# A change to a kernel

A Trainium2 kernel in raw Bass. Each change is traced through the code before it is run; then its result is given, and at the end why.

## The inputs

From the reference program:

~~~python
D_MODEL = 1024
BATCH = 1
SEQ = 512
DEPTH = 1
HEAD_DIM = 64
N_BRANCHES = 4
BRANCH_WIDTH = D_MODEL // 4
A_HEADS = BRANCH_WIDTH // HEAD_DIM
A_PATTERNS = ((128, 1), (512, 4), (2048, 16))
A_BLOCK = 128
B_HEADS = BRANCH_WIDTH // HEAD_DIM
B_LATENT = D_MODEL // 16
IDX_HEADS = 8
IDX_DIM = 32
TOPK_MAX = 256
TOPK_DIV = 4
Q_BLOCK = 128
C_HEADS = 4
C_KEY_DIM = 32
C_VAL_DIM = BRANCH_WIDTH // C_HEADS
C_GATE_RANK = 16
C_GATE_TAU = 16.0
C_CHUNK = 64
D_HEADS = 4
D_HEAD_SIZE = BRANCH_WIDTH // D_HEADS
D_DECAY_RANK = 16
D_ICLR_RANK = 16
D_GATE_RANK = 32
D_GN_EPS = 64e-5
D_IN_WIDTH = 3 * BRANCH_WIDTH + D_DECAY_RANK + D_ICLR_RANK + D_GATE_RANK
RPB_BUCKETS = 32
RPB_MAX_DIST = 2048
RPB_HEADS = A_HEADS + B_HEADS
MOE_GROUPS = 4
MOE_PER_GROUP = 8
MOE_EXPERTS = MOE_GROUPS * MOE_PER_GROUP
MOE_TOPK = 2
MOE_HIDDEN = 256
DN_ALPHA = (2 * DEPTH) ** 0.25
DN_BETA = (8 * DEPTH) ** -0.25
LN_EPS = 1e-5
IN_WIDTH = sum(w for _, w in IN_SPLITS)
DEPTH_2 = 2
GRID_W = 64
def setup_inputs(seed=0):
    out = dict(first_inputs(seed))
    for name, value in second_inputs(seed + 1).items():
        if name != "x":
            out[name + "_2"] = value
    return out
def setup_inputs(seed=0):
    import zlib
    import numpy as np
    out = dict(_drawn_inputs(seed))
    spreads = {}
    factors = {'b_kv_gain': 3.473,
     'c_norm_gain': 3.212,
     'd_w2': 3.517,
     'd_a0': 3.596,
     'd_k_k': 8.0,
     'd_k_a': 3.297,
     'd_gn_w': 4.162,
     'd_gn_b': 8.0,
     'router_g_bias': 6.278,
     'router_e_bias': 6.493,
     'norm_mem_g_2': 8.0,
     'ret_norm_g_2': 6.73,
     'pool_scale_2': 4.256,
     'na_q_norm_g_2': 8.0,
     'na_k_norm_g_2': 8.0,
     'na_rpb_2': 56.615,
     'mem_q_norm_g_2': 8.0,
     'mem_k_norm_g_2': 8.0,
     'norm_ffn_g_2': 2.965}
    for name, (base, spread) in spreads.items():
        noise = np.random.default_rng([zlib.crc32(name.encode()), seed]).standard_normal(out[name].shape)
        drawn = base * np.exp(spread * noise) if base else spread * noise
        out[name] = __import__('jax').numpy.asarray(drawn.astype(out[name].dtype))
    for name, factor in factors.items():
        out[name] = (out[name] * factor).astype(out[name].dtype)
    return out
~~~

## The kernel

This version passes the check below. Parts that the changes do not touch are left out, as marked.

~~~python
import math
from contextlib import ExitStack, contextmanager
import numpy as np
import concourse.bass as bass
from concourse import mybir
F32 = mybir.dt.float32
F32R = mybir.dt.float32r
ALU = mybir.AluOpType
ACT = mybir.ActivationFunctionType
AX = mybir.AxisListType
SEQ, D, FF, LAYERS, EXPERTS = 512, 1024, 2816, 2, 32
KT = D // 128
CHUNK = 2048
SLOTS = 2
# ... lines 15 to 17 left out
STRIP = 896
# ... lines 19 to 24 left out
ROWS = 128
OVERFLOW = 2 * SEQ // (ROWS + 1)
BLOCKS = EXPERTS + OVERFLOW
# ... lines 28 to 53 left out
        self.engine, self.sem, self.n = engine, sem, 0
# ... lines 55 to 58 left out
class Stream:
    def __init__(self, nc, ctx, dram):
        self.dram = dram
        self.raw = ctx.enter_context(nc.sbuf_tensor("w_raw", [128, SLOTS, CHUNK], F32))
# ... lines 63 to 89 left out
    def divide(self, pool):
        for c in range(self.n_split, self.to_split):
# ... lines 92 to 98 left out
            pool.tensor_tensor(self.lo[:, s, :], self.raw[:, s, :], self.hi[:, s, :].bitcast(F32),
                               ALU.subtract).then_inc(self.split, 1)
        self.n_split = self.to_split
    def round(self, act, c):
# ... lines 103 to 106 left out
        act.activation(self.hi[:, s, :], self.raw[:, s, :], ACT.Copy).then_inc(self.rounded, 1)
    def subtract(self, engine, upto=None):
        upto = self.to_split if upto is None else upto
        for c in range(self.n_split, upto):
            s = c % SLOTS
            engine.wait_ge(self.rounded, self.turn + (c + 1))
            engine.tensor_tensor(self.lo[:, s, :], self.raw[:, s, :], self.hi[:, s, :].bitcast(F32),
                                 ALU.subtract).then_inc(self.split, 1)
# ... lines 115 to 144 left out
class EarlyGates:
    def __init__(self, k, nc, ctx, first_chunk, tiles, banks, out):
        self.k, self.first, self.tiles, self.banks, self.out = k, first_chunk, tiles, banks, out
        self.loaded = [ctx.enter_context(nc.semaphore(f"gate_w_loaded{s}")) for s in range(2)]
        self.x_in = ctx.enter_context(nc.semaphore("gate_x_in"))
        self.made = ctx.enter_context(nc.semaphore("gate_made"))
        self.copied = ctx.enter_context(nc.semaphore("gate_copied"))
        self.stored = [ctx.enter_context(nc.semaphore(f"gate_stored{s}")) for s in range(2)]
        self.blocks = self.n_copied = self.n_stored = 0
    def load(self, sp, chunk):
        sp.dma_start(self.k.ws.raw[:, chunk % 2, :], self.k.ws.dram[self.first + chunk, :, :]).then_inc(
# ... lines 156 to 176 left out
    def copy(self, act, n):
        for j in range(self.n_copied, self.n_copied + n):
            act.wait_ge(self.made, j + 1)
            if j >= 2:
                act.wait_ge(self.stored[j % 2], 16 * (j // 2))
            act.activation(self.rows[:, j % 2, :], self.k.bank[self.banks[j]][:, :], ACT.Copy).then_inc(self.copied, 1)
        self.n_copied += n
    def move(self, sp, n):
        for j in range(self.n_stored, self.n_stored + n):
            sp.wait_ge(self.copied, j + 1)
            sp.dma_start(self.out[j, :, :], self.rows[:, j % 2, :]).then_inc(self.stored[j % 2], 16)
# ... lines 188 to 200 left out
def stage(k, *names, drained=False):
    nc = k.nc
    with ExitStack() as ctx:
        sems = [ctx.enter_context(nc.semaphore(n)) for n in names]
        with nc.Block(no_gpsimd_drain=not drained) as block:
            yield (block, *sems)
        for s in sems:
            nc.sync.sem_clear(s)
        nc.all_engine_barrier()
# ... lines 210 to 222 left out
def split_start(k):
    names = ("zeroed", "consts_in", "x_in", "rounded_x", "split_x")
    def scalar(act, zeroed, consts_in, x_in, rounded_x, split_x):
# ... lines 226 to 228 left out
        for t in range(KT):
            act.activation(k.xh[:, t, :], k.res[:, t, :], ACT.Copy).then_inc(rounded_x, 1)
# ... lines 231 to 241 left out
    def vector(dve, zeroed, consts_in, x_in, rounded_x, split_x):
# ... lines 243 to 249 left out
        for t in range(KT):
            dve.wait_ge(rounded_x, t + 1)
            dve.tensor_tensor(k.xl[:, t, :], k.res[:, t, :], k.xh[:, t, :].bitcast(F32), ALU.subtract).then_inc(
# ... lines 253 to 326 left out
def norm_programs(k, src, gain, bias, eps, mean, buffers, hi=None, lo=None, out=None, n=SEQ, loads=()):
# ... lines 328 to 349 left out
    def scalar(act, summed, mean_ready, centred, squared, square_used, log_ready, rstd_ready, scaled,
# ... lines 351 to 358 left out
        act.activation(rstd, k.bank[1][:, 0:n], ACT.Ln, scale=1.0 / D, bias=eps).then_inc(log_ready, 1)
# ... lines 360 to 368 left out
    def vector(dve, summed, mean_ready, centred, squared, square_used, log_ready, rstd_ready, scaled,
               rounded, tile_done, order, loads_in):
        if mean:
            dve.wait_ge(summed, 1)
            dve.tensor_scalar(mu, k.bank[0][:, 0:n], 1.0 / D, None, ALU.mult).then_inc(mean_ready, 1)
            dve.wait_ge(mean_ready, 1)
            for t in range(KT):
                dve.tensor_tensor(cent[:, t, :], src[:, t, :], mu, ALU.subtract).then_inc(centred, 1)
# ... lines 377 to 401 left out
def scale_programs(k, gain, buffer, loads=()):
# ... lines 403 to 419 left out
    def vector(dve, scaled, rounded, tile_done, loads_in):
        for i in range(KT + 1):
# ... lines 422 to 429 left out
            dve.scalar_tensor_tensor(k.xl[:, t, :], buffer[:, t % 3, :], gain(t), k.xh[:, t, :].bitcast(F32), ALU.mult,
                                     ALU.subtract).then_inc(tile_done, 1)
# ... lines 432 to 442 left out
def merge(k, scale_residual, x_dram=None, early=(), early_dram=None, eps=None):
    ws = k.ws
    late = [u for u in range(4 * KT) if u not in early]
    with memory(k, yh=("r", KT, SEQ), yl=("r", KT, SEQ), mh=("r", KT, SEQ), ml=("r", KT, SEQ), sig=(2, SEQ),
# ... lines 447 to 451 left out
        with stage(k, "gate_ready", "sigmoid_ready", "branch_ready", "banks_free", "branch_rounded", "merge_order",
# ... lines 453 to 488 left out
            def _(act):
# ... lines 490 to 496 left out
                for t in range(KT):
                    act.activation(yh[:, t, :], k.yb[:, t, :], ACT.Copy).then_inc(rounded, 1)
# ... lines 499 to 514 left out
            def _(dve):
# ... lines 516 to 518 left out
                for t in range(KT):
                    dve.wait_ge(rounded, t + 1)
                    dve.tensor_tensor(yl[:, t, :], k.yb[:, t, :], yh[:, t, :].bitcast(F32), ALU.subtract).then_inc(
                        branch_split, 1)
                for dt in range(KT):
# ... lines 524 to 535 left out
                    dve.tensor_tensor(ml[:, dt, :], part[:, 0, :], mh[:, dt, :].bitcast(F32), ALU.subtract).then_inc(
# ... lines 537 to 547 left out
def product_programs(k, tiles_in, hi, lo, scale_residual, eps, sq, banks):
    names = ("product_ready", "product_added", "squared", "square_used", "summed", "log_ready", "rstd_ready")
    ws = k.ws
    bank, sum_bank = [k.bank[b] for b in banks[0:2]], k.bank[banks[2]]
# ... lines 552 to 568 left out
    def scalar(act, product_ready, product_added, squared, square_used, summed, log_ready, rstd_ready):
# ... lines 570 to 576 left out
        act.activation(k.rstd, sum_bank[:, :], ACT.Ln, scale=1.0 / D, bias=eps).then_inc(log_ready, 1)
# ... lines 578 to 610 left out
def attention(k, units, outs, probt, strip_loads=(), gates=None, kept=None):
# ... lines 612 to 615 left out
    with memory(k, att_p=(6, SEQ), att_s=(6, 4)) as (prob, small), \
# ... lines 617 to 637 left out
        def _(pe):
            for s in range(steps + 3):
# ... lines 640 to 653 left out
                if 0 <= s - 2 < steps:
                    for v in (2 * s - 4, 2 * s - 3):
                        pe.wait_ge(probs_ready, v + 1)
                        if v >= 2:
                            pe.wait_ge(turned_copied, v - 1)
# ... lines 659 to 661 left out
                        last.then_inc(turned, 1)
                w = s - 3
                if w >= 0:
                    pe.wait_ge(turned_copied, 2 * w + 2)
# ... lines 666 to 679 left out
        def _(act):
            if kept:
                act.preload_act_table_set("natural_log_exp_and_others")
                for p in range(2):
                    act.activation(kept["work"][:, p, :], kept["rows"][p], ACT.Square).then_inc(kept_squared, 1)
            for s in range(steps + 4):
# ... lines 686 to 698 left out
                if 0 <= s - 2 < steps:
                    for v in (2 * s - 4, 2 * s - 3):
                        n = units[v]["n"]
                        act.wait_ge(turned, v + 1)
                        if s >= 4:
                            act.wait_ge(unit_done, s - 3)
                        act.activation(probt[:, v % 4, 0:n], turn_bank(v)[:, 0:n], ACT.Copy).then_inc(turned_copied, 1)
                w = s - 4
                if w >= 0 and w % 4 == 3:
                    act.wait_ge(unit_done, w + 1)
                    act.activation(outs[w // 4], out_bank(w // 4)[:, :], ACT.Copy).then_inc(out_copied, 1)
# ... lines 710 to 712 left out
        def _(dve):
            step = Order(dve, order)
            for s in range(steps + 1):
# ... lines 716 to 719 left out
                    step(dve.tensor_tensor(y, y, kept["work"][:, p, :], ALU.mult))
                    step(dve.scalar_tensor_tensor(y, y, kept["gain"](p), kept["gate"](p), ALU.mult, ALU.mult))
                if s < steps:
                    for i in (2 * s, 2 * s + 1):
# ... lines 724 to 726 left out
                        if i >= 6:
                            dve.wait_ge(turned, i - 5)
# ... lines 729 to 768 left out
def head_norm(k, jobs, gates=None):
# ... lines 770 to 812 left out
def turn(k, jobs):
    with stage(k, "turned", "turned_copied") as (block, turned, turned_copied):
        @block.tensor
        def _(pe):
            for i, (_, srcs) in enumerate(jobs):
                if i >= 2:
                    pe.wait_ge(turned_copied, i - 1)
                for j, s in enumerate(srcs):
                    last = pe.transpose(k.bank[i % 2][:, 128 * j:128 * j + 128], s, const(k, "ident"))
                last.then_inc(turned, 1)
        @block.vector
        def _(dve):
            for i, (out, srcs) in enumerate(jobs):
                dve.wait_ge(turned, i + 1)
                dve.tensor_copy(out, k.bank[i % 2][:, 0:128 * len(srcs)]).then_inc(turned_copied, 1)
# ... lines 828 to 942 left out
def mixer_c(k, pj, cv):
# ... lines 944 to 946 left out
    with memory(k, cum=(SEQ,), dec=(8,), e_tmp=(SEQ,), qd=(SEQ,), ki=(SEQ,), ku=(SEQ,), kut=(4, 128), att=(4, 4, 128),
                st=(8, 256)) as (cum, dec, tmp, qd, ki, ku, kut, att, st):
        with stage(k, "gate_ready", "abs_ready", "exp_ready", "log_ready", "cum_ready", "decays_ready",
# ... lines 950 to 973 left out
            def _(dve):
# ... lines 975 to 987 left out
                dve.tensor_tensor(chunked(tmp[:, :]), last, chunked(cum[:, :]), ALU.subtract).then_inc(cum_ready, 1)
# ... lines 989 to 996 left out
        with stage(k, "att_ready", "att_masked", "update_ready", "silu_ready", "states_ready", "out_ready",
# ... lines 998 to 1031 left out
            def _(dve):
# ... lines 1033 to 1042 left out
                mask = const(k, "gla_mask").rearrange("p (a t) -> p a t", a=1).to_broadcast([128, 4, 128])
# ... lines 1044 to 1058 left out
def mixer_d(k, pj, av, cv):
# ... lines 1060 to 1065 left out
    lg, cw, ic, ga = wk[0:2], wk[2:4], wk[4:6], wk[6:8]
    kk, bonus = rs[0:2], rs[2:4]
    at, bt = rs[4:6], rs[6:8]
# ... lines 1069 to 1073 left out
    with memory(k, tl=(SEQ,), zs=(2, 4)) as (tl, zs):
# ... lines 1075 to 1092 left out
        with stage(k, "inner_ready", "low_ready", "sigmoids_ready", "gates_copied", "vector_order") as (
                block, inner_ready, low_ready, sigmoids_ready, gates_copied, order):
            @block.scalar
            def _(act):
                act.activation(tl[0:16, :], low[0:16, :], ACT.Tanh).then_inc(inner_ready, 1)
                act.activation(tl[32:48, :], low[32:48, :], ACT.Copy).then_inc(inner_ready, 1)
                act.activation(tl[64:96, :], low[64:96, :], ACT.Sigmoid).then_inc(inner_ready, 1)
                act.wait_ge(low_ready, 6)
                for p in range(2):
                    act.activation(lg[p], k.bank[p][:, :], ACT.Sigmoid, bias=p1("w0", p)).then_inc(sigmoids_ready, 1)
# ... lines 1103 to 1131 left out
        with stage(k, "squared", "summed", "norm_ready", "exponent_ready", "exps_ready", "exps_used",
# ... lines 1133 to 1148 left out
            def _(act):
# ... lines 1150 to 1155 left out
                for p in range(2):
# ... lines 1157 to 1159 left out
                    act.activation(e_a, lg[p], ACT.Exp).then_inc(exps_ready, 1)
# ... lines 1161 to 1164 left out
            def _(dve):
# ... lines 1166 to 1174 left out
                for p in range(2):
# ... lines 1176 to 1181 left out
                    dve.tensor_tensor(c, c, mid, ALU.subtract).then_inc(exponent_ready, 1)
                    dve.wait_ge(exponent_ready, 3 * p + 2)
                    dve.tensor_tensor(lg[p], cw[p], lg[p], ALU.subtract).then_inc(exponent_ready, 1)
# ... lines 1185 to 1225 left out
def delta_chunks(k, at, bt, kt, rt, vt, btt, ktt, zs, free):
    SETS, LAG = 15, 3
    four = lambda ap: ap.rearrange("p (h t) -> p h t", h=4)
    wide = lambda name, n: const(k, name).rearrange("p (a t) -> p a t", a=1).to_broadcast([128, n, 128])
# ... lines 1230 to 1237 left out
    before = lambda c, n: SETS * (c // 2) + n
# ... lines 1239 to 1416 left out
def moe(k, gain1, bias1, gain2, bias2):
# ... lines 1418 to 1420 left out
    assert ws.n_loaded == c0 and ws.n_split == c0 and ws.blocks == 16 * c0
    ws.skipped, ws.limit = EARLY_CHUNKS + EXPERTS * MOE_CHUNKS, None
    ws.plan(0)
    ws.to_load = c0 + SLOTS
    ident, ones, up, numbers = const(k, "ident"), const(k, "ones"), const(k, "up"), const(k, "count")
    route_bias = k.mats1[:, 512:548]
# ... lines 1427 to 1450 stand in the diff
                             (nrm[:, 0:2, :], nrm[:, 0:3, :], nrm[:, 3, :], nrm[:, 4, :], nrm[:, 5:13, :]),
                             out=k.res)[1]
        flat = lambda t, a: t[:, 4 * a:4 * a + 4, :].rearrange("p a n -> p (a n)")
        g_raw = [ws.raw[:, 0, :], ws.raw[:, 1, :], raw[:, 0, :], raw[:, 1, :]]
# ... lines 1455 to 1460 stand in the diff
        scattered = [scattered0, scattered1]
        picked_in = [picked_in0, picked_in1, picked_in2, picked_in3]
        x_rows = [work[:, D * s:D * s + D] for s in range(3)]
        y_rows = [work[:, D * s:D * s + D] for s in (3, 4)]
        small = [work[:, 5 * D + 256 * s:5 * D + 256 * s + 256] for s in range(6)]
        silu, mid, hid = small[0:2], small[2:4], small[4:6]
        first_y = [raw[:, 2, 0:D], raw[:, 2, D:2 * D], x_rows[0], x_rows[1]]
        second_y = [raw[:, 0, 0:D], raw[:, 0, D:2 * D], raw[:, 1, 0:D], raw[:, 1, D:2 * D]]
        row_hot = [work[:, 3 * D + 128 * n:3 * D + 128 * n + 128] for n in range(8)]
        block_hot = [work[:, 4 * D + BLOCKS * n:4 * D + BLOCKS * n + BLOCKS] for n in range(8)]
        squares = [work[:, D * n:D * n + D].rearrange("p (t n) -> p t n", n=128) for n in (2, 3)]
# ... lines 1472 to 1474 left out
        def _(sp):
# ... lines 1476 to 1479 left out
            def load_g(b):
                for part in range(2):
                    c = 2 * b + part
                    if c >= 4:
                        sp.wait_ge(g_split, c - 3)
                    sp.dma_start(g_raw[c % 4], weights(b, part)).then_inc(g_loaded[c % 4], 16)
            def load_d(b):
                if b >= 3:
                    sp.wait_ge(y_ready, 2 * b - 4)
                elif b:
                    sp.wait_ge(rows_turned, 8)
                sp.dma_start(d_raw[b % 3], weights(b, 2)).then_inc(d_loaded[b % 3], 16)
            sp.dma_start(router[:, :, :], k.dram["router"]).then_inc(router_in, 16)
# ... lines 1493 to 1495 left out
            for q in range(4):
                sp.wait_ge(rows_out, 2 * q + 2)
                sp.dma_start(k.rows_dram[128 * q:128 * q + 128, :], xtm[:, q, :]).then_inc(rows_stored, 16)
# ... lines 1499 to 1504 left out
            overflow = [sp.value_load(extra[0:1, b:b + 1], min_val=0, max_val=EXPERTS - 1) for b in range(OVERFLOW)]
            for b in range(EXPERTS, BLOCKS):
                load_g(b)
                load_d(b)
            sp.wait_ge(g_split, 2 * BLOCKS)
            ws.load(sp)
            for s in range(2):
                sp.wait_ge(scattered[s], 16 * ((BLOCKS + 1 - s) // 2))
# ... lines 1513 to 1521 left out
        def _(pool):
            def gather(b):
                if b < 3:
                    if b == 0:
                        pool.wait_ge(x_cleared, 1)
# ... lines 1527 to 1530 left out
                pool.indirect_dma_start(x_rows[b % 3], None, k.rows_dram,
                                        bass.IndirectOffsetOnAxis(ids[:, 0, b:b + 1], 0), bounds_check=SEQ - 1,
                                        oob_is_err=False).then_inc(gathered[b % 3], 16)
            def scatter(b):
                pool.wait_ge(y_low, b + 1)
                pool.wait_ge(y_high, b + 1)
                pool.indirect_dma_start(k.picked_dram, bass.IndirectOffsetOnAxis(ids[:, 1, b:b + 1], 0),
                                        y_rows[b % 2], None, bounds_check=2 * SEQ - 1,
                                        oob_is_err=False).then_inc(scattered[b % 2], 16)
# ... lines 1540 to 1547 left out
        def _(pe):
            norm["tensor_start"](pe, *norm_sems)
            pe.wait_ge(router_in, 16)
            for t in range(KT):
                norm["tensor"](pe, t, *norm_sems)
                for q in range(4):
                    last = pe.matmul(k.bank[4 + q][:, 0:36], k.res[:, t, tile(q)], router[:, t, :], start=t == 0,
# ... lines 1555 to 1563 left out
            for q in range(4):
                for r in range(q):
                    pe.matmul(k.bank[0][:, 32 * q:32 * q + 32], ones, mask[:, r, :], start=r == 0, stop=False)
                pe.matmul(k.bank[0][:, 32 * q:32 * q + 32], up, mask[:, q, :], start=q == 0, stop=True)
            for q in range(4):
                last = pe.matmul(k.bank[1][:, 0:32], ones, mask[:, q, :], start=q == 0, stop=q == 3)
            last.then_inc(ranks_ready, 1)
            pe.wait_ge(places_ready, 2)
            for n in range(8):
                last = pe.matmul(k.bank[4][:, 0:BLOCKS], row_hot[n], block_hot[n], start=n == 0, stop=n == 7)
            last.then_inc(slots_ready, 1)
            def gate_up(b):
                out = k.bank[b % 2][:, :]
                for t in range(KT):
                    c = 2 * b + t // 4
                    if t % 4 == 0:
                        pe.wait_ge(g_split, c + 1)
                        pe.wait_ge(x_split, c + 1)
                    hi, lo = (g[c % 4][:, 512 * (t % 4):512 * (t % 4) + 512] for g in (g_hi, g_lo))
                    xh, xl = gh[:, b % 2, tile(t)], gl[:, b % 2, tile(t)]
# ... lines 1584 to 1586 left out
                    if t == 3:
                        last.then_inc(g_used, 1)
                last.then_inc(hidden_ready, 1)
            def turn_rows(b):
                pe.wait_ge(gathered[b % 3], 16 * (b // 3 + 1))
                for half in range(2):
                    for t in range(4):
                        last = pe.transpose(k.bank[2 + half][:, tile(t)], x_rows[b % 3][:, tile(4 * half + t)], ident)
                    last.then_inc(x_turned, 1)
            def down(b):
                pe.wait_ge(turned_copied, b + 1)
                pe.wait_ge(d_loaded[b % 3], 16 * (b // 3 + 1))
# ... lines 1599 to 1606 stand in the diff
                    last.then_inc(y_ready, 1)
            def turn_hidden(b):
                pe.wait_ge(mixed, b + 1)
                for u in range(2):
                    last = pe.transpose(k.bank[6][:, tile(u)], mid[b % 2][:, tile(u)], ident)
                last.then_inc(turned, 1)
            turn_rows(0)
            for b in range(BLOCKS):
                gate_up(b)
                if b + 1 < BLOCKS:
# ... lines 1617 to 1620 left out
            down(BLOCKS - 1)
# ... lines 1622 to 1628 left out
            for q in range(4):
                pe.wait_ge(normed, q + 1)
                if q == 0:
                    pe.wait_ge(y_low, BLOCKS)
                    pe.wait_ge(y_high, BLOCKS)
                for t in range(KT):
                    last = pe.transpose(k.bank[2 * q + t // 4][:, tile(t % 4)], xtm[:, q, tile(t)], ident)
# ... lines 1636 to 1641 left out
        def _(act):
            def rounds(c):
                act.wait_ge(g_loaded[c % 4], 16 * (c // 4 + 1))
                if c >= 4:
                    if c % 2:
                        act.wait_ge(hidden_ready, (c - 4) // 2 + 1)
                    else:
                        act.wait_ge(g_used, (c - 4) // 2 + 1)
                act.activation(g_hi[c % 4], g_raw[c % 4], ACT.Copy).then_inc(g_rounded, 1)
            def rows_back(n):
                act.wait_ge(rows_turned, n + 1)
                act.activation(xtm[:, n // 2, halves[n % 2]], k.bank[2 + n % 2][:, :], ACT.Copy).then_inc(rows_out, 1)
            def round_rows(b):
                for half in range(2):
                    act.wait_ge(x_turned, 2 * b + half + 1)
# ... lines 1657 to 1662 stand in the diff
                    act.wait_ge(scattered[b % 2], 16 * (b // 2))
                act.activation(y_rows[b % 2][:, 0:SEQ], k.bank[4][:, :], ACT.Copy).then_inc(y_low, 1)
            rounds(0)
            rounds(1)
            norm["scalar"](act, *norm_sems)
            for n in range(3):
                rows_back(n)
            act.wait_ge(best_ready, 1)
            act.activation(m[:, :, 4:8], lg[:, :, 0:4], ACT.Exp).then_inc(exp_ready, 1)
# ... lines 1672 to 1676 left out
            rounds(3)
            round_rows(0)
            for b in range(BLOCKS):
                act.wait_ge(hidden_ready, b + 1)
                act.activation(silu[b % 2], k.bank[b % 2][:, 0:256], ACT.Silu).then_inc(silu_ready, 1)
                if b + 1 < BLOCKS:
# ... lines 1683 to 1691 stand in the diff
                for t in range(4):
                    last = act.activation(k.res[:, t, tile(q)], k.bank[2 * q][:, tile(t)], ACT.Identity, scale=gain2(t),
                                          bias=bias2(t))
                last.then_inc(res_ready, 1)
                act.wait_ge(res_ready, q + 1)
                act.wait_ge(res_ready2, q + 1)
# ... lines 1698 to 1701 left out
            for q in range(4):
                mean, rstd, shift = moments[:, q, 0:1], moments[:, q, 2:3], moments[:, q, 3:4]
                act.wait_ge(summed_y, q + 1)
                act.activation(rstd, moments[:, q, 1:2], ACT.Ln, bias=k.eps[:, 4:5]).then_inc(rstd_done, 1)
# ... lines 1706 to 1708 left out
                act.activation(shift, mean, ACT.Copy, scale=rstd).then_inc(rstd_done, 1)
                act.wait_ge(rstd_done, 4 * q + 3)
                act.activation(shift, shift, ACT.Copy, scale=-1.0).then_inc(rstd_done, 1)
                act.wait_ge(rstd_done, 4 * q + 4)
                act.activation(xtm[:, q, :], xtm[:, q, :], ACT.Identity, scale=rstd, bias=shift).then_inc(normed, 1)
# ... lines 1714 to 1717 left out
            act.activation(k.rstd, k.bank[0][:, :], ACT.Ln, scale=1.0 / D, bias=k.eps[:, 1:2]).then_inc(log_ready, 1)
# ... lines 1719 to 1721 left out
        def _(dve):
            norm["vector"](dve, *norm_sems)
            dve.wait_ge(norm_sems[norm_names.index("tile_done")], KT)
            dve.memset(work[:, 0:3 * D], 0.0).then_inc(x_cleared, 1)
            step = Order(dve, order)
            bc = lambda ap, n: ap.to_broadcast([128, 4, n])
            hots = [hot[:, 0, :, :], hot[:, 1, :, :]]
            dve.wait_ge(logits_ready, 1)
            for q in range(4):
                step(dve.tensor_tensor(lg[:, q, :], k.bank[4 + q][:, 0:36], route_bias, ALU.add))
            step(dve.tensor_reduce(m[:, :, 0:1], lg[:, :, 0:4], AX.X, ALU.max))
            step(dve.tensor_tensor(pick[:, :, :], lg[:, :, 0:4], bc(m[:, :, 0:1], 4), ALU.is_equal))
            dve.tensor_tensor(lg[:, :, 0:4], lg[:, :, 0:4], bc(m[:, :, 0:1], 4), ALU.subtract).then_inc(best_ready, 1)
            step(dve.tensor_tensor(pick[:, :, :], pick[:, :, :], four("rank8")[:, :, 0:4], ALU.mult))
            step(dve.tensor_reduce(m[:, :, 1:2], pick[:, :, :], AX.X, ALU.max))
            step(dve.tensor_tensor(pick[:, :, :], pick[:, :, :], bc(m[:, :, 1:2], 4), ALU.is_equal))
# ... lines 1738 to 1740 left out
            spread = pick[:, :, :].rearrange("p q (g a) -> p (q g) a", a=1).to_broadcast([128, 16, 8])
# ... lines 1742 to 1755 left out
            dve.tensor_tensor(mask[:, :, :], hots[0], hots[1], ALU.add).then_inc(mask_ready, 1)
            dve.tensor_tensor(m[:, :, 3:4], m[:, :, 1:2], m[:, :, 0:1], ALU.subtract).then_inc(best_ready, 1)
# ... lines 1758 to 1793 left out
            step(dve.tensor_tensor(ob, ob, ex, ALU.subtract))
# ... lines 1795 to 1798 left out
            dve.tensor_tensor(work[:, 3 * D:4 * D].rearrange("p (b e) -> p b e", e=128), first(128), spread8(row, 128),
                              ALU.is_equal).then_inc(places_ready, 1)
            held = work[:, 4 * D:4 * D + 8 * BLOCKS].rearrange("p (b e) -> p b e", e=BLOCKS)
            step(dve.tensor_tensor(held, first(BLOCKS), spread8(blk, BLOCKS), ALU.is_equal))
            dve.tensor_tensor(held, held, spread8(const(k, "ids"), BLOCKS), ALU.mult).then_inc(places_ready, 1)
            dve.wait_ge(slots_ready, 1)
            step(dve.tensor_scalar(slot[:, 0, :], k.bank[4][:, 0:BLOCKS], float(NOWHERE), None, ALU.add))
            step(dve.tensor_copy(ids[:, 1, :], slot[:, 0, :]))
            step(dve.tensor_scalar(slot[:, 1, :], slot[:, 0, :], float(SEQ), -float(SEQ), ALU.is_ge, ALU.mult))
            step(dve.tensor_tensor(slot[:, 1, :], slot[:, 1, :], slot[:, 0, :], ALU.add))
            dve.tensor_copy(ids[:, 0, :], slot[:, 1, :]).then_inc(ids_ready, 1)
            def split(c):
                dve.wait_ge(g_rounded, c + 1)
                dve.tensor_tensor(g_lo[c % 4], g_raw[c % 4], g_hi[c % 4].bitcast(F32), ALU.subtract).then_inc(
                    g_split, 1)
            def split_rows(b):
                for half in range(2):
                    dve.wait_ge(x_rounded, 2 * b + half + 1)
                    dve.tensor_tensor(gl[:, b % 2, halves[half]], k.bank[2 + half][:, :],
                                      gh[:, b % 2, halves[half]].bitcast(F32), ALU.subtract).then_inc(x_split, 1)
            def y_out_high(b):
                dve.wait_ge(y_ready, 2 * b + 2)
                if b >= 2:
                    dve.wait_ge(scattered[b % 2], 16 * (b // 2))
                dve.tensor_copy(y_rows[b % 2][:, SEQ:D], k.bank[5][:, :]).then_inc(y_high, 1)
# ... lines 1824 to 1827 left out
            split(3)
            for b in range(BLOCKS):
                dve.wait_ge(silu_ready, b + 1)
                dve.tensor_tensor(mid[b % 2], silu[b % 2], k.bank[b % 2][:, 256:512], ALU.mult).then_inc(mixed, 1)
                if b + 1 < BLOCKS:
                    split_rows(b + 1)
                if b + 2 < BLOCKS:
# ... lines 1835 to 1844 stand in the diff
                for t in range(4, KT):
                    last = dve.tensor_scalar(k.res[:, t, tile(q)], k.bank[2 * q + 1][:, tile(t - 4)], gain2(t), bias2(t),
                                             ALU.mult, ALU.add)
                last.then_inc(res_ready2, 1)
            for q in range(4):
                x = xtm[:, q, :]
# ... lines 1851 to 1853 left out
                for half in range(2):
                    step(dve.bn_stats(stats[:, q, 6 * half:6 * half + 6], xtm[:, q, halves[half]]))
                dve.bn_aggr(moments[:, q, 0:2], stats[:, q, :]).then_inc(summed_y, 1)
# ... lines 1857 to 1859 left out
def prepare(k, i, par, eps, pj, rv, nv, mk, mv, work, lgam, bias_dram):
# ... lines 1861 to 1867 left out
    at = 2 * SEQ + 2 * STRIP
    sq, r = k.yb[:, 0:2, :], k.yb[:, 2:4, :]
    cos, sin, turned = (k.yb[:, j, :] for j in (4, 5, 6))
# ... lines 1871 to 1876 left out
    decays = decay_strips(k, pj, work)
    with memory(k, made=(2, 512), tab=(60,), region=(4 * n_pad,), memh=("r", KT, 256),
                meml=("r", KT, 256)) as (made, tab, region, memh, meml):
        scaled = work[:, 0:3 * SEQ].rearrange("p (a n) -> p a n", n=SEQ)
# ... lines 1881 to 1884 left out
        with stage(k, "mats_in", "mem_in", "tables_in", "strips_in", "share_in", "tab_in", "sel_in0", "sel_in1",
# ... lines 1886 to 1903 left out
            def _(sp):
# ... lines 1905 to 1912 left out
                sp.dma_start(work[:, 0:2 * STRIP], tables[:, 2 * SEQ:at]).then_inc(strips_in, 16)
# ... lines 1914 to 1993 left out
            def _(act):
# ... lines 1995 to 1999 left out
                act.activation(work[:, :], region[:, 0:2048], ACT.Square).then_inc(mem_squared, 1)
                for j in range(T2_TILES):
# ... lines 2002 to 2011 left out
                    if j == 1:
                        act.wait_ge(mem_summed, 1)
                        act.activation(mem_rstd, k.bank[7][:, 0:256], ACT.Ln, scale=1.0 / D, bias=eps).then_inc(
# ... lines 2015 to 2033 left out
                    if j == 7:
                        act.dma_start(share, tables[:, at:at + 2 * SEQ].rearrange("p (a n) -> p a n", n=SEQ)).then_inc(
# ... lines 2036 to 2059 left out
                for stored in bias_stored:
                    act.wait_ge(stored, 64)
            @block.vector
            def _(dve):
# ... lines 2064 to 2069 left out
                def decay(h):
                    d = decays[h]
                    step(dve.tensor_scalar(d, work[:, STRIP:2 * STRIP], lgam[:, 2, 4 + h:5 + h], None, ALU.mult))
                    dve.scalar_tensor_tensor(d, work[:, 0:STRIP], lgam[:, 2, h:h + 1], d, ALU.mult, ALU.add).then_inc(
                        powers_ready, 1)
                def memory_low(t):
                    dve.wait_ge(mem_rounded, t + 1)
                    dve.scalar_tensor_tensor(meml[:, t, :], memt[:, t, :], par("mem", t), memh[:, t, :].bitcast(F32),
                                             ALU.mult, ALU.subtract).then_inc(mem_split, 1)
                def rotation(t):
# ... lines 2080 to 2084 left out
                    dve.tensor_tensor(turned, k.bank[4 + t % 2][:, :], sin, ALU.mult).then_inc(rotated_read, 1)
# ... lines 2086 to 2092 left out
                def pool_sums(p):
# ... lines 2094 to 2104 left out
                    dve.tensor_tensor(sums[:, p, 0:SEQ], sums[:, p, 0:SEQ], pv, ALU.subtract).then_inc(pool_ready, 1)
# ... lines 2106 to 2166 left out
def retention(k, pj, rv, decays, loads):
    with memory(k, wsc=(2, 4, SEQ)) as wsc:
        with stage(k, "scores_ready", "scores_used", "out_ready", "out_copied", "silu_done", "loads_in") as (
# ... lines 2170 to 2201 left out
            def _(dve):
                for u in range(16):
                    t, half = divmod(u, 2)
# ... lines 2205 to 2212 left out
                for p in range(2):
                    dve.wait_ge(out_ready, 4 * p + 4)
                    for half in range(2):
                        rows = slice(64 * half, 64 * half + 64)
                        dve.tensor_copy(k.yb[rows, p, :], k.bank[4 + 2 * p + half][rows, :]).then_inc(out_copied, 1)
def grid_bias_loads(bias, bias_dram):
    out = []
    for half in range(2):
# ... lines 2221 to 2255 left out
def feed_forward(k, gain, eps, next_params):
    ws = k.ws
    nf = FF // 128
    with memory(k, fh=("r", nf, SEQ), fl=("r", nf, SEQ), work=(3, SEQ)) as (fh, fl, work):
# ... lines 2260 to 2263 left out
        with stage(k, "act_ready", "lin_ready", "silu_ready", "pair_read", "halved", "vector_order", "params_in", *norm_names,
# ... lines 2265 to 2299 left out
            def _(dve):
                norm["vector"](dve, *norm_sems)
                step = Order(dve, order)
                for j in range(nf):
# ... lines 2304 to 2307 left out
                    dve.wait_ge(pair_read, j + 1)
                    step(dve.tensor_copy(fh[:, j, :], mid[:, 0, :]))
                    dve.tensor_tensor(fl[:, j, :], mid[:, 0, :], fh[:, j, :].bitcast(F32), ALU.subtract).then_inc(
                        halved, 1)
                    dve.wait_ge(halved, j + 1)
                product["vector"](dve, *product_sems)
def store_out(k, c0):
    ws = k.ws
    end = c0 + LAYERS * LAYER_CHUNKS
    with stage(k, "spare0", "spare1", "spare2", "spare3", "spare4", "spare5", "stored") as (block, _, _, _, _, _, _, stored):
        @block.sync
        def _(sp):
            sp.dma_start(k.dram["outT"], k.res[:, :, :]).then_inc(stored, 16)
            sp.wait_ge(stored, 16)
            for c in (end + 1, end + 2):
                sp.wait_ge(ws.loaded[c % SLOTS], 16 * (c // SLOTS + 1))
def build(nc, dram):
    with ExitStack() as ctx:
        k = Kernel(nc, dram)
        k.bank = [ctx.enter_context(nc.psum_tensor(f"bank{b}", [128, 512], F32)) for b in range(8)]
        k.ws = Stream(nc, ctx, dram["weights"])
        k.xh, k.xl, k.res, k.consts, k.par1, k.par2, k.mats1, k.mats2, k.eps = ctx.enter_context(memory(
            k, xh=("r", KT, SEQ), xl=("r", KT, SEQ), res=(KT, SEQ), consts=(CONSTS,), par1=(P1_COLS,),
            par2=(P2_COLS,), mats1=(548,), mats2=(256,), eps=(5,)))
        k.bias_once = nc.dram_tensor("distance_bias_once", (8, 1024), F32, kind="Internal").ap()
        bias_dram = nc.dram_tensor("distance_bias", (8, 128, 1024), F32, kind="Internal").ap()
        k.rows_dram = nc.dram_tensor("token_rows", (SEQ, D), F32, kind="Internal").ap()
        k.picked_dram = nc.dram_tensor("picked_rows", (2 * SEQ, D), F32, kind="Internal").ap()
        grid_dram = nc.dram_tensor("grid_bias", (60, 4096), F32, kind="Internal").ap()
        gate_dram = nc.dram_tensor("early_gates", (len(EARLY), 128, SEQ), F32, kind="Internal").ap()
        gate_sems = ctx.enter_context(ExitStack())
        k.gates = EarlyGates(k, nc, gate_sems, PROJECT_CHUNKS, len(EARLY),
                             [7 if 7 <= j < 10 else 6 + j % 2 for j in range(len(EARLY))], gate_dram)
# ... lines 2341 to 2358 left out
        ctx.enter_context(halves_of_weights(k))
# ... lines 2360 to 2466 left out
def layer_tables():
    half = 32
# ... lines 2469 to 2493 left out
def device_arrays(v):
# ... lines 2495 to 2525 left out
    router = np.concatenate([v["router_g"][0], v["router_e"][0]], axis=1)
# ... lines 2527 to 2558 left out
~~~

## The check

Each version is built for the chip and then run in the instruction-level simulator with its race detector on. The run must end, and the outputs must be finite and agree with the reference within bounds. A version can fail by a data race, a semaphore race, a deadlock, NaN or inf, wrong values, a read of memory that it has not written, or a refusal by the build. The simulator fills memory that was never written with NaN and refuses most reads of bytes that still belong to an earlier tile. The race detector takes semaphore waits and drains, with what follows from them, as order. Queue order serves between TensorE's matmuls and transposes, except in the row-tile case below; on another engine it does not order a compute instruction's write after an earlier compute instruction's read, whatever the distance. It also counts as data races, when nothing orders them, two engines on one PSUM bank and 32-partition quadrant, reads included; two matmuls from different row tiles of one tiling mode into one bank and quadrant; and two Pool instructions in which different Q7 cores both read or both write the same 16 partitions, the cores being counted from each operand's start partition. A wait on an engine's compute instruction covers its earlier compute instructions. Most reads of SBUF or PSUM bytes last written under another tensor's name are refused, padding included.

## Change 1, to the kernel above

~~~diff
--- before.py
+++ after.py
@@ -1427,24 +1427,25 @@
     four = lambda name: const(k, name).rearrange("p (q e) -> p q e", q=4)
     norm_names = norm_programs(k, k.res, gain1, bias1, k.eps[:, 0:1], True, (None,) * 5, out=k.res)[0]
     with memory(k, raw=(3, CHUNK), work=(13 * SEQ,), gh=("r", 2, KT * ROWS), gl=("r", 2, KT * ROWS), xtm=(4, D),
-                router=(KT, 36), lg=(4, 36), pick=(4, 4), m=(4, 8), le=(4, 32), wide=(4, 32), hot=(2, 4, 32),
-                gates=(2, 4), mask=(4, 32), rank=(4, 32), per=(4, 32), cmp=(OVERFLOW, 32), at=(6, 8),
-                slot=(2, BLOCKS), stats=(4, 12), moments=(4, 4), ids=("i", 2, BLOCKS), extra=("i", 8)) as (
-            raw, work, gh, gl, xtm, router, lg, pick, m, le, wide, hot, gates, mask, rank, per, cmp, at, slot,
-            stats, moments, ids, extra), \
+                router=(KT, 36), lg=(4, 36), pick=(4, 4), m=(4, 8),
+                gates=(2, 4), cmp=(OVERFLOW, 32), at=(6, 8), slot=(2, BLOCKS), stats=(4, 12), moments=(4, 4),
+                ids=("i", 2, BLOCKS), extra=("i", 8), d_hi=("r", 2, SEQ), d_lo=("r", 2, SEQ), hid_hi=("r", 256),
+                hid_lo=("r", 256)) as (
+            raw, work, gh, gl, xtm, router, lg, pick, m, gates, cmp, at, slot, stats, moments, ids, extra, d_hi, d_lo,
+            hid_hi, hid_lo), \
             stage(k, "router_in", "logits_ready", "exp_ready", "best_ready", "rows_turned", "rows_out", "rows_stored",
                   "mask_ready", "ranks_ready", "places_ready", "slots_ready", "ids_ready", "vector_order",
                   "g_loaded0", "g_loaded1", "g_loaded2", "g_loaded3", "d_loaded0", "d_loaded1", "d_loaded2",
                   "g_rounded", "g_split", "g_used", "x_cleared", "gathered0", "gathered1", "gathered2",
                   "x_turned", "x_rounded", "x_split", "hidden_ready", "silu_ready", "mixed", "turned",
-                  "turned_copied", "y_ready", "y_low", "y_high", "scattered0", "scattered1", "picked_in0", "picked_in1", "picked_in2", "picked_in3", "summed_y",
+                  "turned_copied", "hidden_rounded", "hidden_split", "d_rounded", "d_split", "y_ready", "y_low", "y_high", "scattered0", "scattered1", "picked_in0", "picked_in1", "picked_in2", "picked_in3", "summed_y",
                   "rstd_done", "normed", "back_turned", "res_ready", "res_ready2", "tail_square_used", "tail_log_ready", "squared_rows", "params_in", *norm_names, drained=True) as (
                 block, router_in, logits_ready, exp_ready, best_ready, rows_turned, rows_out, rows_stored,
                 mask_ready, ranks_ready, places_ready, slots_ready, ids_ready, order,
                 g_loaded0, g_loaded1, g_loaded2, g_loaded3, d_loaded0, d_loaded1, d_loaded2,
                 g_rounded, g_split, g_used, x_cleared, gathered0, gathered1, gathered2,
                 x_turned, x_rounded, x_split, hidden_ready, silu_ready, mixed, turned,
-                turned_copied, y_ready, y_low, y_high, scattered0, scattered1, picked_in0, picked_in1, picked_in2, picked_in3, summed_y,
+                turned_copied, hidden_rounded, hidden_split, d_rounded, d_split, y_ready, y_low, y_high, scattered0, scattered1, picked_in0, picked_in1, picked_in2, picked_in3, summed_y,
                 rstd_done, normed, back_turned, res_ready, res_ready2, square_used, log_ready, squared_rows, params_in, *norm_sems):
         nrm = work[:, :].rearrange("p (a n) -> p a n", n=SEQ)
         norm = norm_programs(k, k.res, gain1, bias1, k.eps[:, 0:1], True,
@@ -1455,6 +1456,10 @@
         g_hi = [ws.hi[:, 0, :], ws.hi[:, 1, :], flat(k.xh, 0), flat(k.xh, 1)]
         g_lo = [ws.lo[:, 0, :], ws.lo[:, 1, :], flat(k.xl, 0), flat(k.xl, 1)]
         d_raw = [raw[:, 2, :], flat(k.res, 0), flat(k.res, 1)]
+        first_half = lambda b: d_raw[b % 3].rearrange("p (u n) -> p u n", u=2)[:, :, 0:SEQ]
+        table = lambda n, w=128: work[:, 5 * D + n:5 * D + n + w].rearrange("p (q e) -> p q e", e=32)
+        le, wide, mask, rank, per = (table(128 * n) for n in range(5))
+        hot = table(640, 256).rearrange("p (a q) e -> p a q e", a=2)
         g_loaded = [g_loaded0, g_loaded1, g_loaded2, g_loaded3]
         d_loaded = [d_loaded0, d_loaded1, d_loaded2]
         gathered = [gathered0, gathered1, gathered2]
@@ -1599,8 +1604,16 @@
                 if b:
                     pe.wait_ge(y_low, b)
                     pe.wait_ge(y_high, b)
+                pe.wait_ge(hidden_split, b + 1)
+                pe.wait_ge(d_split, b + 1)
                 for half in range(2):
                     for u in range(2):
+                        if half == 0:
+                            hh, hl = hid_hi[:, tile(u)], hid_lo[:, tile(u)]
+                            pe.matmul(k.bank[4][:, :], hh, d_hi[:, u, :], start=u == 0, stop=False)
+                            pe.matmul(k.bank[4][:, :], hh, d_lo[:, u, :], start=False, stop=False)
+                            last = pe.matmul(k.bank[4][:, :], hl, d_hi[:, u, :], start=False, stop=u == 1)
+                            continue
                         last = pe.matmul(k.bank[4 + half][:, :], hid[b % 2][:, tile(u)],
                                          d_raw[b % 3][:, D * u + SEQ * half:D * u + SEQ * half + SEQ],
                                          start=u == 0, stop=u == 1)
@@ -1657,6 +1670,16 @@
                     if b >= 2:
                         act.wait_ge(hidden_ready, b - 1)
                     act.activation(gh[:, b % 2, halves[half]], k.bank[2 + half][:, :], ACT.Copy).then_inc(x_rounded, 1)
+            def round_down(b):
+                act.wait_ge(d_loaded[b % 3], 16 * (b // 3 + 1))
+                if b:
+                    act.wait_ge(y_ready, 2 * b - 1)
+                act.activation(d_hi[:, :, :], first_half(b), ACT.Copy).then_inc(d_rounded, 1)
+            def round_hidden(b):
+                act.wait_ge(turned, b + 1)
+                if b:
+                    act.wait_ge(y_ready, 2 * b - 1)
+                act.activation(hid_hi[:, :], k.bank[6][:, 0:256], ACT.Copy).then_inc(hidden_rounded, 1)
             def y_out_low(b):
                 act.wait_ge(y_ready, 2 * b + 1)
                 if b >= 2:
@@ -1683,9 +1706,12 @@
                     round_rows(b + 1)
                 if b + 2 < BLOCKS:
                     rounds(2 * b + 4)
+                round_hidden(b)
+                if b + 2 < BLOCKS:
                     rounds(2 * b + 5)
                 if b:
                     y_out_low(b - 1)
+                round_down(b)
             y_out_low(BLOCKS - 1)
             def rows_to_features(q):
                 act.wait_ge(back_turned, 2 * q + 1)
@@ -1835,10 +1861,16 @@
                     split(2 * b + 4)
                 dve.wait_ge(turned, b + 1)
                 dve.tensor_copy(hid[b % 2], k.bank[6][:, 0:256]).then_inc(turned_copied, 1)
+                dve.wait_ge(hidden_rounded, b + 1)
+                dve.tensor_tensor(hid_lo[:, :], k.bank[6][:, 0:256], hid_hi[:, :].bitcast(F32),
+                                  ALU.subtract).then_inc(hidden_split, 1)
                 if b + 2 < BLOCKS:
                     split(2 * b + 5)
                 if b:
                     y_out_high(b - 1)
+                dve.wait_ge(d_rounded, b + 1)
+                dve.tensor_tensor(d_lo[:, :, :], first_half(b), d_hi[:, :, :].bitcast(F32),
+                                  ALU.subtract).then_inc(d_split, 1)
             y_out_high(BLOCKS - 1)
             def rows_to_features(q):
                 dve.wait_ge(back_turned, 2 * q + 2)
~~~

### Trace

1. The diff, hunk by hunk.
   - Memory list: `le, wide, hot, mask, rank, per` leave; `d_hi`, `d_lo` (r, 2x512) and `hid_hi`, `hid_lo` (r, 256) arrive. Semaphores `hidden_rounded, hidden_split, d_rounded, d_split` are added in both lists.
   - Views: `first_half` over `d_raw`; the six tables move to `work` from column 5D, 896 columns.
   - PE `down`: two new waits; half 0 becomes three products per `u` into bank 4.
   - ACT: `round_down` (d_raw to d_hi) and `round_hidden` (bank 6 to hid_hi).
   - ACT loop: `round_hidden(b)` before `rounds(2 * b + 5)`, `round_down(b)` at the end.
   - DVE loop: `hid_lo` from bank 6 after the copy into `hid`; `d_lo` at the end.

2. Names and counts. Both semaphore lists insert the four names between `turned_copied` and `y_ready`, in one order. The memory tuple ends `ids, extra, d_hi, d_lo, hid_hi, hid_lo`, and the unpacking matches. The list closes.

3. Space. Removed are 896 words (3584 bytes), added 2560 words (10240), so the net is +6656 bytes per partition. The moe list is now raw 24576, work 26624, gh and gl 16384, xtm 16384, small ones 3952, new 10240, which is 98160. `feed_forward` holds 2 x 22 x 2048 + 6144 = 96256. The persistent total includes `CONSTS`, whose value is left out, so the full sum cannot be formed. This stays a small open risk.

4. Do the moved tables fit and survive? `work` has 6656 columns; 5D = 5120. The five tables take 5120 to 5760 and `hot` 5760 to 6016. The row hots end at 4096 and the block hots at 4096 + 8 x 39 = 4408, so there is no overlap. `small` begins at 5120: silu 5120 to 5632, mid 5632 to 6144. Silu and mid are written only after `hidden_ready`, hence after the gather of rows, which needs ids, which follow the table arithmetic on DVE. `mask` is read by PE before `ranks_ready`, and that precedes the slots. Before routing, the norm uses nrm[10] and nrm[11] there; DVE waits `tile_done` to KT and `logits_ready` before the first table write. Some routing lines are left out; on the printed ones the move closes.

5. `first_half(b)`. `d_raw` is 2048 wide, split into u = 2 by 1024, columns 0:512. The old operand was `D * u + SEQ * half` with half 0, giving 0:512 and 1024:1536. The columns are the same. Half 1 still reads fp32 `hid` and `d_raw` at D*u + 512.

6. The arithmetic of half 0. u=0: hh*d_hi with start, hh*d_lo, hl*d_hi; u=1: the same three, the last one with stop. Only one start falls in bank 4, so the bits are cleared once. The dropped lo*lo term is the usual one in this kernel. `last` for half 0 is the third product, and `last.then_inc(y_ready, 1)` is at the end of the half. The `continue` applies to the inner loop, so the increment remains.

7. Can `d_raw` be reloaded under the new readers? `load_d(3)` waits `y_ready` 2, which is all of down(0). down(0) waited `d_split` 1, so both `round_down(0)` and the DVE subtraction are finished. For b=20: `y_ready` 36 is down(17) done, and slot 20 % 3 = 17 % 3. This closes.

8. Are `d_hi`, `d_lo`, `hid_hi`, `hid_lo` overwritten early? For b=1 ACT waits `y_ready` 1, the first half of down(0), the last reader of all four. DVE writes the lo parts only after `hidden_rounded` 2 or `d_rounded` 2, which carry that wait. The last trip, b=38, waits 75 = half 0 of down(37). Closes.

9. Can it deadlock? PE's per-trip lines after gate_up are left out. A down(b-1) before turn_hidden(b) fits the passing `turned_copied` guard of bank 6. For down(0), ACT needs `turned` 1 and `d_loaded`, with `rounds(5)` needing `hidden_ready` 1; DVE needs those results plus `split(5)`. None needs down(0). For trip 1, `round_hidden(1)` needs `y_ready` 1 and `turned` 2, and down(0) precedes those. No cycle shows. In trip 37, `rounds` is skipped by the guard and both new calls still run.

10. Who touches bank 6 and when? PE writes it with `last.then_inc(turned, 1)`. ACT then does `act.wait_ge(turned, b + 1)` and `act.activation(hid_hi[:, :], k.bank[6][:, 0:256], ...)`. DVE does `dve.wait_ge(turned, b + 1)` and `dve.tensor_copy(hid[b % 2], k.bank[6][:, 0:256]).then_inc(turned_copied, 1)`. Does anything place the ACT read after the DVE copy, or before it? At b=0, `turned` 1 releases both. ACT has no wait on `turned_copied`, and `if b` skips the `y_ready` wait. DVE waits `hidden_rounded` 1 only after its copy has been issued, so that wait orders the subtraction and not the copy.

11. Could an earlier wait order the pair indirectly? At b=1, ACT waits `y_ready` 1, which reaches back to the trip 0 copy. The trip 1 copy follows `mixed` 2 and `turned` 2. ACT's waits before `round_hidden(1)` are on `hidden_ready`, `x_turned`, `g_loaded`, `g_used` or `hidden_ready`, `turned` and `y_ready` 1; none follows the trip 1 copy. In the other direction, DVE's waits before the copy concern silu, x_rounded and g_rounded for c = 2b+4, all issued on ACT before `round_hidden`. The two reads stay unordered in every trip.

12. Does a read with a read matter here? Both cover all 128 partitions, columns 0:256, so the same bank and every quadrant. The Trainium skill on PSUM, in its bank collision section, says ScalarE and VectorE reads of one bank and quadrant at once raise the collision error, reads included. The check counts such a pair as a data race. The later DVE subtraction from bank 6 is ordered by `hidden_rounded`, and bank 6's next PE write is held by `hidden_split` under the order of step 9.

13. Weighing. Values, reload guards, semaphore counts and progress close on the printed lines. Space is unresolved but modest. The bank 6 pair has no ordering wait from trip 0 on and does not depend on a left-out line. The forecast is a data race: a PSUM bank conflict between ACT's `round_hidden` read and DVE's copy into `hid`.

Verdict before the run: it fails with a data race (chance of passing: 4 in 100).

### Result

The version failed with a data race.

~~~text
PsumBankConflict: PSUM bank conflict (core 0): DVE READ(bank6) and the earlier Activation READ(bank6) both use PSUM bank 6, partitions 0-31, and nothing orders them: the earlier instruction is Activation instruction #270 and engine DVE is only synchronized with Activation instructions through #269.
Prior Instruction I-8933 : ACT Activation wait:S[turned]>=1 out=[dt.float32r@hid_hi_80_set:[[256, 128], [1, 256]]] in=[dt.float32@bank6_set:[[512, 128], [1, 256]], 0, 1, 0] func=ActivationFunctionType.Copy  update:S[hidden_rounded]++1
Current Instruction I-10069 : DVE TensorCopy wait:S[turned]>=1 out=[dt.float32@work_62_set+6144:[[6656, 128], [1, 256]]] in=[dt.float32@bank6_set:[[512, 128], [1, 256]]]  update:S[turned_copied]++1
~~~

## Trying a fix

Step 10 found this fault. Activation instruction #270 is `round_hidden` at `turned` 1; DVE, synchronized only through #269, is the `turned_copied` copy from bank 6. A repair can order these reads; waiting for the copy's own count does so on every trip.

~~~diff
--- before.py
+++ after.py
@@ -1677,5 +1677,5 @@
                 act.activation(d_hi[:, :, :], first_half(b), ACT.Copy).then_inc(d_rounded, 1)
             def round_hidden(b):
-                act.wait_ge(turned, b + 1)
+                act.wait_ge(turned_copied, b + 1)
                 if b:
                     act.wait_ge(y_ready, 2 * b - 1)
~~~

The ACT read now follows the DVE copy, and the DVE subtraction follows the ACT read through `hidden_rounded`. The copy of trip b needs only `split(2 * b + 4)` and ACT work issued before `round_hidden(b)`, so no cycle appears. The next copy's increment comes after a later `silu_ready`, so the count is safe. No space is added. The remaining risk is a second fault in left-out routing or PE lines, hidden so far by this one. Chance of passing: 88 in 100.

The patched version stopped with an error in the simulator.

~~~text
RuntimeError: Attempt to update semaphore #114 square_used but it's being used by a software dma
~~~

### A second try, on top of the first

The run shows the first fault gone and another that it hid. The message says that an instruction updated semaphore #114, `square_used`, while that number counts as used by a software DMA; it names neither stage nor DMA. In `moe` the Pool queue's indirect DMAs use `gathered` and `scattered`. The change inserts four names before `scattered0` and `scattered1`, moving them from places 39 and 40 of the list to 43 and 44, and moves `norm_names` by four as well. Likely one of those moves, or the larger total, made a software DMA's number meet a `square_used`; the number assignment is not printed. A repair must restore the former list. Moving the names to its end would keep the larger total. Instead `silu_ready` can count ACT's three events per trip and `turned_copied` DVE's three.

~~~diff
--- before.py
+++ after.py
@@ -1439,5 +1439,5 @@
                   "g_rounded", "g_split", "g_used", "x_cleared", "gathered0", "gathered1", "gathered2",
                   "x_turned", "x_rounded", "x_split", "hidden_ready", "silu_ready", "mixed", "turned",
-                  "turned_copied", "hidden_rounded", "hidden_split", "d_rounded", "d_split", "y_ready", "y_low", "y_high", "scattered0", "scattered1", "picked_in0", "picked_in1", "picked_in2", "picked_in3", "summed_y",
+                  "turned_copied", "y_ready", "y_low", "y_high", "scattered0", "scattered1", "picked_in0", "picked_in1", "picked_in2", "picked_in3", "summed_y",
                   "rstd_done", "normed", "back_turned", "res_ready", "res_ready2", "tail_square_used", "tail_log_ready", "squared_rows", "params_in", *norm_names, drained=True) as (
                 block, router_in, logits_ready, exp_ready, best_ready, rows_turned, rows_out, rows_stored,
@@ -1446,5 +1446,5 @@
                 g_rounded, g_split, g_used, x_cleared, gathered0, gathered1, gathered2,
                 x_turned, x_rounded, x_split, hidden_ready, silu_ready, mixed, turned,
-                turned_copied, hidden_rounded, hidden_split, d_rounded, d_split, y_ready, y_low, y_high, scattered0, scattered1, picked_in0, picked_in1, picked_in2, picked_in3, summed_y,
+                turned_copied, y_ready, y_low, y_high, scattered0, scattered1, picked_in0, picked_in1, picked_in2, picked_in3, summed_y,
                 rstd_done, normed, back_turned, res_ready, res_ready2, square_used, log_ready, squared_rows, params_in, *norm_sems):
         nrm = work[:, :].rearrange("p (a n) -> p a n", n=SEQ)
@@ -1600,11 +1600,9 @@
                     last.then_inc(x_turned, 1)
             def down(b):
-                pe.wait_ge(turned_copied, b + 1)
+                pe.wait_ge(turned_copied, 3 * b + 3)
                 pe.wait_ge(d_loaded[b % 3], 16 * (b // 3 + 1))
                 if b:
                     pe.wait_ge(y_low, b)
                     pe.wait_ge(y_high, b)
-                pe.wait_ge(hidden_split, b + 1)
-                pe.wait_ge(d_split, b + 1)
                 for half in range(2):
                     for u in range(2):
@@ -1675,10 +1673,10 @@
                 if b:
                     act.wait_ge(y_ready, 2 * b - 1)
-                act.activation(d_hi[:, :, :], first_half(b), ACT.Copy).then_inc(d_rounded, 1)
+                act.activation(d_hi[:, :, :], first_half(b), ACT.Copy).then_inc(silu_ready, 1)
             def round_hidden(b):
-                act.wait_ge(turned_copied, b + 1)
+                act.wait_ge(turned_copied, 3 * b + 1)
                 if b:
                     act.wait_ge(y_ready, 2 * b - 1)
-                act.activation(hid_hi[:, :], k.bank[6][:, 0:256], ACT.Copy).then_inc(hidden_rounded, 1)
+                act.activation(hid_hi[:, :], k.bank[6][:, 0:256], ACT.Copy).then_inc(silu_ready, 1)
             def y_out_low(b):
                 act.wait_ge(y_ready, 2 * b + 1)
@@ -1854,5 +1852,5 @@
             split(3)
             for b in range(BLOCKS):
-                dve.wait_ge(silu_ready, b + 1)
+                dve.wait_ge(silu_ready, 3 * b + 1)
                 dve.tensor_tensor(mid[b % 2], silu[b % 2], k.bank[b % 2][:, 256:512], ALU.mult).then_inc(mixed, 1)
                 if b + 1 < BLOCKS:
@@ -1862,14 +1860,14 @@
                 dve.wait_ge(turned, b + 1)
                 dve.tensor_copy(hid[b % 2], k.bank[6][:, 0:256]).then_inc(turned_copied, 1)
-                dve.wait_ge(hidden_rounded, b + 1)
+                dve.wait_ge(silu_ready, 3 * b + 2)
                 dve.tensor_tensor(hid_lo[:, :], k.bank[6][:, 0:256], hid_hi[:, :].bitcast(F32),
-                                  ALU.subtract).then_inc(hidden_split, 1)
+                                  ALU.subtract).then_inc(turned_copied, 1)
                 if b + 2 < BLOCKS:
                     split(2 * b + 5)
                 if b:
                     y_out_high(b - 1)
-                dve.wait_ge(d_rounded, b + 1)
+                dve.wait_ge(silu_ready, 3 * b + 3)
                 dve.tensor_tensor(d_lo[:, :, :], first_half(b), d_hi[:, :, :].bitcast(F32),
-                                  ALU.subtract).then_inc(d_split, 1)
+                                  ALU.subtract).then_inc(turned_copied, 1)
             y_out_high(BLOCKS - 1)
             def rows_to_features(q):
~~~

The stage again takes the passing version's names in their former order, so every semaphore should get its former number. On ACT, silu, `round_hidden` and `round_down` make counts 3b+1 to 3b+3; on DVE the copy, `hid_lo` and `d_lo` do the same. Each wait on ACT and DVE still names its former event, and PE's one wait at 3b+3 covers its three former ones, so no cycle is added. The risks are a left-out wait on `silu_ready` or `turned_copied`, and a later fault not yet reached. Chance of passing: 84 in 100.

The patched version passed the check.

The last run confirms that both faults are gone in the simulator; the patched version was not run on a chip. The patch cures the bank 6 race and keeps the change's arithmetic. The cause given for the semaphore error is a guess about left-out allocation: the pass shows that the former list avoids the error, not which number met which. "A repair must restore the former list" is unproven. In the first forecast, "needs only" omits PE's `turned`, whose transposes wait for DVE's `mixed`; neither waits for `round_hidden(b)`.

## Why change 1 failed

Two engines on one PSUM bank and 32-partition quadrant need an order, reads included. The check states this, and the Trainium skill's PSUM page agrees. Before the change, the printed loop had only DVE reading bank 6, so `turned` was enough.

The second message gives another rule: a semaphore that counts as used by a software DMA may not be updated as `square_used` was. With the former list of names the kernel had passed.

A chip is exposed to the first fault too. The PSUM page measured overlapping ScalarE and VectorE reads raising `PSUM_COLLISION`, mostly with wrong data. Whether these two reads overlap in time on a chip was not run.

The trace in hindsight. The forecast was right, by the true cause. Step 10 decided it, and step 11 excluded an indirect order.
Step 11 has an incomplete list: "ACT's waits before `round_hidden(1)` are on" leaves out, among others, `act.wait_ge(d_loaded[b % 3], 16 * (b // 3 + 1))`, met at value 16 in `round_down(0)`. `load_d(0)` waits on no DVE copy, so the conclusion stands. Its list for DVE likewise leaves out `turned` and the waits of earlier trips; none of them carries the ACT read of the same trip.
The recounted figures hold: +6656 bytes, 98160 bytes, `y_ready` 36 and 75.
Steps 9 and 12 inferred the left-out PE order, and step 3 left the space total open. The patched version keeps all the new buffers and passed, so the space suffices, and the run ended without deadlock.
The trace named no second fault. Step 2 matched the four added semaphore names but did not ask which semaphores they displaced; the first try's run then stopped on `square_used`, for which that shift is a likely but unproven cause.

To carry over. When a change gives a second engine a read in a PSUM bank and 32-partition quadrant that another engine reads or writes, check that the two accesses are ordered, directly or through other waits. A shared wait on the producer does not order two readers, and a wait that an engine meets after its own read does not place that read after the other's. When a change adds semaphores, check also whether the shift or the larger total can make one meet a software DMA's.
